# A change to a kernel

A Trainium2 kernel in raw Bass. Each change is traced through the code before it is run; then its result is given, and at the end why.

## The inputs

From the reference program:

~~~python
D_MODEL = 2048
BATCH = 1
SEQ = 256
DEPTH = 1
SGU_WIDTH = D_MODEL // 2
SGU_CHUNK = 128
SGU_GROUPS = 8
SGU_GROUP_DIM = SGU_WIDTH // SGU_GROUPS
HY_WIDTH = D_MODEL // 2
HY_ORDER = 2
HY_SHORT = 3
HY_EMB = 33
HY_BANDS = (HY_EMB - 1) // 2
HY_FILTER_HIDDEN = 64
HY_DIRS = 2
HY_DECAY_TARGET = 1e-2
HY_FAST_DECAY = 0.3
HY_SLOW_DECAY = 1.5
HY_FILTER_INIT_SCALE = 0.05
N_BRANCHES = 2
D_FF = 4 * D_MODEL
IN_WIDTH = 2 * SGU_WIDTH + (HY_ORDER + 1) * HY_WIDTH + N_BRANCHES * D_MODEL
N_MOD = 6
DEEPNORM_ALPHA = (2.0 * DEPTH) ** 0.25
DEEPNORM_BETA = (8.0 * DEPTH) ** -0.25
LN_EPS = 1e-5
DEPTH_2 = 2
N_MIXERS = 4
WIDTH = D_MODEL
EPS = 1e-6
CONV_WIDTH = 31
HG_HEAD_DIM = 128
HG_HEADS = WIDTH // HG_HEAD_DIM
HG_CHUNK = 64
DA_HEAD_DIM = 128
DA_HEADS = WIDTH // (2 * DA_HEAD_DIM)
DA_V_DIM = 2 * DA_HEAD_DIM
ROPE_THETA = 500000.0
ROPE_DIM = DA_HEAD_DIM // 4
Q_BLOCK = 128
FN_GROUPS = 8
FN_GROUP_DIM = WIDTH // FN_GROUPS
N_CONV = len(range(0, DEPTH_2, N_MIXERS))
def setup_inputs(seed=0):
    out = dict(first_inputs(seed))
    for name, value in second_inputs(seed + 1).items():
        if name != "x":
            out[name + "_2"] = value
    return out
def setup_inputs(seed=0):
    import zlib
    import numpy as np
    out = dict(_drawn_inputs(seed))
    spreads = {}
    factors = {'b_ada': 5.045,
     'b_in': 8.0,
     'sgu_ln_g': 8.0,
     'sgu_ln_b': 41.454,
     'sgu_b': 8.0,
     'hy_conv_b': 8.0,
     'hy_w1': 5.436,
     'hy_b1': 8.0,
     'hy_w2': 4.649,
     'hy_b2': 8.0,
     'hy_freq': 8.0,
     'hy_w3': 4.556,
     'b_o': 5.813,
     'b_m1': 8.0,
     'b_m2': 5.63,
     'conv_norm_2': 3.957,
     'conv_dw_b_2': 2.985,
     'conv_ln_g_2': 5.181,
     'conv_ln_b_2': 5.761,
     'hgrn_o_norm_2': 46.968,
     'hgrn_norm_2': 3.548,
     'hgrn_lb_fwd_2': 3.014,
     'hgrn_lb_bwd_2': 3.115}
    for name, (base, spread) in spreads.items():
        noise = np.random.default_rng([zlib.crc32(name.encode()), seed]).standard_normal(out[name].shape)
        drawn = base * np.exp(spread * noise) if base else spread * noise
        out[name] = __import__('jax').numpy.asarray(drawn.astype(out[name].dtype))
    for name, factor in factors.items():
        out[name] = (out[name] * factor).astype(out[name].dtype)
    return out
~~~

## The kernel

This version passes the check below. Parts that the changes do not touch are left out, as marked.

~~~python
import math
from collections import deque
from contextlib import ExitStack
import numpy as np
import concourse.bass as bass
from concourse import mybir
F32 = mybir.dt.float32
F32R = mybir.dt.float32r
U8 = mybir.dt.uint8
ACT = mybir.ActivationFunctionType
ALU = mybir.AluOpType
P = 128
T = 256
D = 2048
ALPHA = 2.0 ** 0.25
RING = 4
NSPLIT = 4
NTRIPLE = 9
NEARLY = 3
ZH, ZU, ZV, ZG = 16, 0, 8, 40
def columns():
    at, off = {}, 0
    for name, n in (("c", 16), ("b_ada", 96), ("b_in", 72), ("sgu_ln_g", 8), ("sgu_ln_b", 8),
                    ("hy_conv_w", 72), ("hy_conv_b", 24), ("hy_skip", 16), ("b_o", 16),
                    ("ln1_g", 16), ("ln1_b", 16), ("b_m1", 64), ("b_m2", 16), ("ln2_g", 16), ("ln2_b", 16),
                    ("conv_norm_2", 16), ("conv_dw_2", 31 * 16), ("conv_dw_b_2", 16), ("conv_ln_g_2", 16),
                    ("conv_ln_b_2", 16), ("hgrn_norm_2", 16), ("hgrn_lb_fwd_2", 32), ("hgrn_lb_bwd_2", 32),
                    ("hgrn_o_norm_2", 1)):
        at[name] = (off, n)
        off += n
    return at, off
COLS, NCOLS = columns()
def shape_constants():
    f = np.float32
    L = T
# ... lines 36 to 60 left out
class Program:
    def __init__(self, nc, sem):
        self.nc = nc
        self.sem = sem
        self.queue = {e: [] for e in ("PE", "ACT", "DVE", "POOL", "SP")}
        self.now = {}
        self.count = {}
        self.phase("p0")
    def phase(self, name):
        for e in ("PE", "ACT", "DVE", "POOL"):
            self.now[e] = self.sem(f"{name}_{e}")
            self.count[self.now[e].name] = 0
    def op(self, engine, fn, *waits, signal=True):
        token = None
        if signal:
            s = self.now[engine]
            self.count[s.name] += 1
            token = (s, self.count[s.name])
        self.queue[engine].append((flat(waits), fn, token and (token[0], 1)))
        return token
    def dma(self, engine, sem, out, in_, *waits):
        self.count[sem.name] = self.count.get(sem.name, 0) + 16
        token = (sem, self.count[sem.name])
        self.queue[engine].append((flat(waits), lambda e: e.dma_start(out, in_), (sem, 16)))
        return token
    def emit(self, engine, eng):
        known = {}
        for waits, fn, inc in self.queue[engine]:
            for s, v in waits:
                if known.get(s.name, 0) < v:
                    eng.wait_ge(s, v)
                    known[s.name] = v
            if fn is None:
                continue
            ins = fn(eng)
            if inc:
                ins.then_inc(*inc)
def flat(waits):
    out = []
    for w in waits:
        if w is None:
            continue
        if isinstance(w, list):
            out += flat(w)
        else:
            out.append(w)
    return out
def build(nc, d, out):
    ctx = ExitStack()
    with ctx:
        _build(nc, ctx, d, out)
def _build(nc, ctx, d, out):
    def sb(name, shape, dt=F32):
        return ctx.enter_context(nc.sbuf_tensor(name, shape, dt))
    def sem(name):
        return ctx.enter_context(nc.semaphore(name))
# ... lines 117 to 121 left out
    with nc.sbuf_tensor("Ah", [P, 16, T], F32R) as Ah, nc.sbuf_tensor("Al", [P, 16, T], F32R) as Al:
        pass
    AF = sb("AF", [P, 2, 4096])
    with nc.sbuf_tensor("Bh", [P, 32, T], F32R) as Bh, nc.sbuf_tensor("Bl", [P, 32, T], F32R) as Bl:
        pass
    BF = sb("BF", [P, 64, T])
    XR = sb("XR", [P, 16, T])
    vec = sb("vec", [P, NCOLS])
    mod = sb("mod", [P, 96])
    ident = sb("ident", [P, P])
    ones = sb("ones", [P, 3, P])
    masks = sb("masks", [P, 8, P], U8)
    tmpA = [sb(f"tmpA{i}", [P, T]) for i in range(4)]
    misc = sb("misc", [P, 5760])
    ps = [ctx.enter_context(nc.psum_tensor(f"ps{i}", [P, 512], F32)) for i in range(8)]
    def col(name, i=0):
        o = COLS[name][0] + i
        return vec[:, o:o + 1]
    s_const = sem("s_const")
    s_scr = [sem(f"s_scr{i}") for i in range(2)]
    maskf = misc[:, 2048:3072].rearrange("p (a b) -> p a b", a=8)
    for dst, name in ((vec, "vec"), (ident, "k_ident")):
        k_tok = dma("SP", s_const, dst[:], d[name])
    for j, n in enumerate((1.0, 1.0 / 1024, 1.0 / 2048)):
        t_ones = op("DVE", lambda e, j=j, n=n: e.memset(ones[:, j, :], n))
    KC = [k_tok, t_ones]
    order = []
    def stream(name, n, parts=(0, 1)):
        for part in parts:
            order.append((name, n, part))
# ... lines 152 to 184 left out
    def load():
        while ring_free and st["dma"] < len(order):
            j = st["dma"]
            name, n, part = order[j]
            i, freed = ring_free.popleft()
            slot_of[j] = i
            arrived[j] = dma("SP", s_ring[i], ring[i][:], d[name][n][:, 8 * part:8 * part + 8, :], freed)
            st["dma"] += 1
    def split_upto(i):
        while st["split"] <= min(i, len(order) - 1):
# ... lines 195 to 200 left out
            freed = half_free.get(h - NSPLIT)
            t1 = op("ACT", lambda e, hi=hi, src=src: e.copy(hi[:], src), arrived[h], freed)
            t2 = op("DVE", lambda e, hi=hi, lo=lo, src=src: e.tensor_tensor(lo[:], src, hi[:].bitcast(F32), ALU.subtract),
                    arrived[h], t1, freed)
# ... lines 205 to 211 left out
    def run_later(part):
        if part == 0:
            todo = list(later)
            del later[:]
            for f in todo:
                f()
            for g in tasks:
                next(g, None)
        for g in list(ticks):
            if next(g, 0) == 0:
                ticks.remove(g)
    def flush():
        while later:
            todo = list(later)
            del later[:]
            for f in todo:
                f()
    def mm_block(dst, kind, rhs, first, last, *waits, halves_of=(0, 1), hold=None):
        tok = None
        for part in halves_of:
# ... lines 232 to 237 left out
            def tile(k, h=h, part=part, hi=hi, lo=lo, last_half=last_half):
                xh, xl, xw = rhs(8 * part + k)
                w0 = [half_ready[h], xw, list(waits)] if k == 0 else [xw]
                s0 = first and part == halves_of[0] and k == 0
                for n, (a, x) in enumerate(((hi, xh), (hi, xl), (lo, xh))):
                    t = op("PE", lambda e, a=a, x=x, s=s0 and n == 0, z=last_half and k == 7 and n == 2:
                           e.matmul(dst, a[:, k, :], x, start=s, stop=z),
                           w0 if n == 0 else [], signal=(k == 7 and n == 2))
                if k == 7:
                    half_free[h] = st["done"] = t
                return t
# ... lines 249 to 255 left out
    def split_operand(hi, lo, src, *waits, low="POOL"):
        t1 = op("ACT", lambda e: e.copy(hi, src), *waits)
        t2 = op(low, lambda e: e.tensor_tensor(lo, src, hi.bitcast(F32), ALU.subtract), t1)
        return [t1, t2]
    main_free = [None, None, None]
    st["bank"] = 0
    def bank():
        st["bank"] = (st["bank"] + 1) % 3
        return st["bank"]
    tmp_free = [None] * 4
    st["tmp"] = 0
    def tmp():
        st["tmp"] = (st["tmp"] + 1) % 4
        return st["tmp"]
    def lagged(hi, lo, ready, low, *free):
        pend = []
        def high(i, x, t):
            pend[i][2] = op("ACT", lambda e: e.copy(hi(i), tmpA[x][:]), t, *free)
        def rest(i, x, t):
            ready[i] = tmp_free[x] = [t, op(low(i), lambda e: e.tensor_tensor(
                lo(i), tmpA[x][:], hi(i).bitcast(F32), ALU.subtract), t, *free)]
        def push(i, x, t):
            pend.append([i, x, t])
            if i >= 1:
                high(*pend[i - 1])
            if i >= 2:
                rest(*pend[i - 2])
            if i == 15:
                high(*pend[15])
                rest(*pend[14])
                rest(*pend[15])
        return push
    Ahi, Alo = lambda i: Ah[:, i, :], lambda i: Al[:, i, :]
    def Bop(ready, base=0):
        return lambda k: (Bh[:, base + k, :], Bl[:, base + k, :], ready[base + k])
    def Aop(ready):
        return lambda k: (Ah[:, k, :], Al[:, k, :], ready[k])
# ... lines 293 to 295 left out
    t_cond = op("DVE", lambda e: e.tensor_tensor(cnd[:], condx, vec[:, COLS["c"][0]:COLS["c"][0] + 16], ALU.mult), t)
    ada = {"n": 0, "at": 0, "read": {}, "last": {}, "mod": None}
    s_ada = [sem(f"s_ada{i}") for i in range(8)]
    ada_slots = [AF[:, (2 + i) // 4, (2 + i) % 4 * 1024:(2 + i) % 4 * 1024 + 1024] for i in range(6)]
# ... lines 300 to 302 left out
    def ada_load():
        j = ada["at"]
        if j >= 192:
            return
        i = j % len(ada_slots)
        ada_here[j] = dma("SP", s_ada[i], ada_slots[i], d["w_ada"][j // 2].rearrange("p a b -> p (a b)")[
            :, 1024 * (j % 2):1024 * (j % 2) + 1024], ada_free[i])
        ada["at"] += 1
    def ada_add(acc):
        j = ada["n"]
# ... lines 313 to 322 left out
        if k == 15:
            g = j // 16
            def reduce():
                bk = bank()
                for c in range(8):
                    tp = op("PE", lambda e, c=c: e.matmul(ps[bk][:, c:c + 1], acc[:, c * P:c * P + P], ones[:, 0, 0:1],
                                                          start=True, stop=True), t, main_free[bk], KC, signal=c == 7)
                ada["read"][id(acc)] = tp
                o = COLS["b_ada"][0] + 8 * g
                main_free[bk] = ada["mod"] = op("DVE", lambda e: e.tensor_tensor(
                    mod[:, 8 * g:8 * g + 8], ps[bk][:, 0:8], vec[:, o:o + 8], ALU.add), tp, KC)
            later.append(reduce)
    def ada_next(acc, upto):
        if ada["n"] < upto:
            ada_load()
            ada_add(acc)
# ... lines 339 to 352 left out
    def filter_loads(names):
        for name in names:
            dst = {"k_dft": dft, "k_feats": feats, "hy_w1": w1, "hy_w2": w2, "hy_b": hb, "hy_w3": w3,
                   "k_window": win}[name]
            fw[name] = dma("SP", s_f[name], dst, d[name], t_cond if name == "k_dft" else None)
    kscr = nc.dram_tensor("kscr", [2, 4, P, 1024], F32, kind="Internal").ap()
    TWO_PI = 2.0 * math.pi
# ... lines 360 to 362 left out
    MAGIC = 12582912.0
    def sine_layer(dst, pre, bcol, *waits):
        t = op("DVE", lambda e: e.tensor_scalar(ha, pre, hb[:, bcol:bcol + 1], hb[:, 2:3], ALU.add, ALU.mult), *waits)
        rel = t
        t = op("DVE", lambda e: e.tensor_scalar(hn, ha, 1.0 / TWO_PI, MAGIC, ALU.mult, ALU.add), t)
        t = op("DVE", lambda e: e.tensor_scalar(hn, hn, MAGIC, None, ALU.subtract), t)
        for c in (C1, C2, C3):
            t = op("DVE", lambda e, c=c: e.scalar_tensor_tensor(ha, hn, -c, ha, ALU.mult, ALU.add), t)
        t = op("DVE", lambda e: e.tensor_scalar(ha, ha, 3.1415925, -3.1415925, ALU.min, ALU.max), t)
        return op("ACT", lambda e: e.activation(dst, ha, ACT.Sin), t), rel
    def filters():
        t = op("PE", lambda e: e.matmul(ps[4][0:64, 0:256], w1, feats, start=True, stop=True),
               [fw[n] for n in ("hy_w1", "k_feats", "hy_w2", "hy_b")])
        yield
        t, rel = sine_layer(h1, ps[4][0:64, 0:256], 0, t, fw["hy_b"])
        yield
        yield
        t = op("PE", lambda e: e.matmul(ps[4][0:64, 0:256], w2, h1, start=True, stop=True), t, rel)
        yield
        t2, rel = sine_layer(h2, ps[4][0:64, 0:256], 1, t)
        yield
        yield
        free = [None, rel, None]
# ... lines 386 to 388 left out
        def windowed():
            t, tt, n, b, u = pend.pop(0)
            free[u] = op("DVE", lambda e: e.tensor_tensor(
                hw[:, tt, n * 512:n * 512 + 512], ps[b][:], win[:, tt, (n % 2) * 512:(n % 2) * 512 + 512],
                ALU.mult), t, fw["k_window"])
            done.append(free[u])
        for tt in range(2):
            for n in range(8):
                b = 3 + i % 3
                t = op("PE", lambda e, tt=tt, n=n, b=b: e.matmul(ps[b][:], h2[:, tt * P:tt * P + P],
                                                                 w3[:, n * 512:n * 512 + 512], start=True, stop=True),
                       t2, free[i % 3], fw["hy_w3"])
                if pend:
# ... lines 402 to 410 left out
        for c in range(4):
            for tt in range(2):
# ... lines 413 to 417 left out
                tb = op("POOL", lambda e, f=f, g=g: e.tensor_tensor(f, f, g, ALU.add), ta)
                tc = op("ACT", lambda e, g=g, tm=tm: e.copy(g, tm), tb)
                hsd[c // 2] += [tb, tc]
                over.append(tc)
# ... lines 422 to 424 left out
        free = [list(free)] * 3
        i = 0
        for o in range(2):
            for q in range(4):
                u = (4 * o + q) % 2
                parts = []
                for ri in range(2):
                    b = 3 + i % 3
                    for m in range(2):
                        for tt in range(2):
                            src = hw[:, tt, ri * 2048 + o * 1024 + q * 256:ri * 2048 + o * 1024 + q * 256 + 256]
                            t = op("PE", lambda e, b=b, m=m, tt=tt, ri=ri, src=src: e.matmul(
                                ps[b][:, m * 256:m * 256 + 256], dft[:, 2 * ri + tt, m * P:m * P + P], src,
                                start=tt == 0, stop=tt == 1), [hsd[o], free[i % 3], fw["k_dft"]] if m + tt == 0 else [],
                                signal=(m + tt == 2))
                    free[i % 3] = op("ACT", lambda e, b=b, u=u, ri=ri: e.copy(
                        ksb[:, u, ri * 512:ri * 512 + 512], ps[b][:]), t, kfree[u], done[-1])
                    parts.append(free[i % 3])
# ... lines 443 to 453 left out
    for j in range(64):
        if ada["at"] < 64:
            ada_load()
        if j == 1:
# ... lines 458 to 508 left out
    BI = lambda n: col("b_in", n)
    filt_free = filters.done
    def conv_chain(i, src, taps, dst, bias_ap, *waits):
        w = [col("hy_conv_w", 24 * j + i) for j in range(3)]
        t = op("DVE", lambda e: e.tensor_scalar(dst, src[:, 0:256], w[0], bias_ap, ALU.mult, ALU.add), *waits)
        for j in (1, 2):
            t = op("DVE", lambda e, j=j: e.scalar_tensor_tensor(dst, src[:, j:j + 256], w[j], dst, ALU.mult, ALU.add), t)
        return t
# ... lines 517 to 523 left out
    def hyena():
# ... lines 525 to 527 left out
        for o in range(2):
            for q in range(4):
                tk = dma("POOL", s_k, khat, kscr[o, q], filters.stored, filters.done, k_free, t_h_all)
                for tt in range(2):
                    for c in range(2):
                        t = op("PE", lambda e, tt=tt, c=c, q=q: e.transpose(
                            ps[4][:, tt * 256 + c * P:tt * 256 + c * P + P], zh(2 * q + c)[:, tt * P:tt * P + P],
                            ident[:]), [zh_ready[2 * q], zh_ready[2 * q + 1], bfree[4], KC], signal=tt + c == 2)
                bfree[4] = t_ut = op("ACT", lambda e: e.copy(ut.rearrange("p a c -> p (a c)"), ps[4][:]), t, ut_free)
                yield
                toks = []
                for ri in range(2):
                    for m in range(2):
                        for tt in range(2):
                            t = op("PE", lambda e, ri=ri, m=m, tt=tt: e.matmul(
                                ps[5 + ri][:, m * 256:m * 256 + 256], dft[:, 2 * ri + tt, m * P:m * P + P],
                                ut[:, tt, :], start=tt == 0, stop=tt == 1), [t_ut, bfree[5 + ri], fw["k_dft"]],
# ... lines 545 to 558 left out
                for ch in range(2):
                    n = 0
                    for m in range(2):
                        for y, base in ((yr, 4), (yi, 6)):
                            t = op("PE", lambda e, ch=ch, m=m, y=y, base=base, n=n: e.matmul(
                                ps[7][:, ch * 256:ch * 256 + 256], y[:, m * 256 + ch * P:m * 256 + ch * P + P],
                                dft[:, base + m, :], start=n == 0, stop=n == 3), [a, c, bfree[7]], signal=n == 3)
# ... lines 566 to 580 left out
    def ln_mean(i, n, row, tile, bankap, ready, free, out):
        out["mean"] = op("PE", lambda e: e.matmul(bankap, ones[:, row, :], tile, start=i == 0, stop=i == n - 1),
                         ready, KC, free)
    sm = sb("sm", [P, 16])
    t_eps = [op("DVE", lambda e, j=j, v=v: e.memset(sm[:, j:j + 1], v)) for j, v in enumerate((1e-5, 1e-6))]
    def square_sums(bk, i, n, row, sq, *waits):
        return op("PE", lambda e: e.matmul(ps[bk][:, 0:256], ones[:, row, :], sq, start=i == 0, stop=i == n - 1), *waits)
    def rsqrt_rows(bk, scale, eps, dst, *waits):
        eps = sm[:, 0:1] if eps == 1e-5 else sm[:, 1:2]
        t = op("ACT", lambda e: e.activation(dst, ps[bk][:, 0:256], ACT.Sqrt, scale=scale, bias=eps), t_eps, *waits)
        yield
        rsqrt_rows.done = op("DVE", lambda e: e.reciprocal(dst, dst), t)
    def layer_norm(group, tiles, n, gs, row, eps, sq, stat, mean, vb, t_mean, ready, var_free, after):
        sqf = [None, None]
        subs = []
        for g in range(n // gs):
# ... lines 597 to 601 left out
            subs.append(ts)
            tq = op("ACT", lambda e, ap=ap, sa=sa: e.activation(sa.rearrange("p (a b) -> p a b", a=gs), ap, ACT.Square),
                    ts, sqf[g % 2])
            for i in range(gs):
                t = square_sums(vb, g * gs + i, n, row, sa[:, i * T:i * T + T], tq, var_free)
            sqf[g % 2] = t
            if (g * gs) % 4 == 0:
# ... lines 609 to 625 left out
    def sgu():
        vn = {}
        def after(i, t):
            vn[i] = op("DVE", lambda e: e.tensor_scalar(vv(i), vv(i), col("sgu_ln_g", i), col("sgu_ln_b", i),
                                                        ALU.mult, ALU.add), t)
        t_mu = op("ACT", lambda e: e.copy(statb[:, 0:256], ps[3][:, 0:256]), vstat["mean"])
        yield from layer_norm(lambda g: vv(g).unsqueeze(1), vv, 8, 1, 1, 1e-5, sgu_sq,
                              statb[:, 256:512], statb[:, 0:256], 3, t_mu, v_ready, t_mu, after)
# ... lines 634 to 638 left out
        for g in range(9):
            if g < 8:
# ... lines 641 to 643 left out
                for n in range(2):
                    t = op("PE", lambda e, g=g, n=n: e.transpose(ps[3][:, n * P:n * P + P],
                                                                 vv(g)[:, n * P:n * P + P], ident[:]), vn[g], bf)
                t_cp = op("ACT", lambda e: e.copy(sgu_sq[0], ps[3][:, 0:256]), t, t_mm.get(g - 1),
                          layer_norm.stat_free)
                yield
                for n in range(2):
                    t2 = op("PE", lambda e, n=n, g=g: e.matmul(ps[3][:, 256 + n * P:256 + n * P + P], vt[n], wst[g % 2],
                                                               start=True, stop=True), t_cp, tw)
                t_mm[g] = t2
                x = tmp()
# ... lines 655 to 664 left out
    for i, n in enumerate(n_in):
        bk = bank()
        dst = ps[bk][:, 0:256]
        t = mm_block(dst, "w_in", Aop(h_ready), True, True, main_free[bk])
        if ZH <= n < ZH + 24:
            j = n - ZH
# ... lines 671 to 706 left out
    for k in range(17):
        if k < 16:
            src, w = (uu(k), u_ready[k]) if k < 8 else (zh(k - 8), zh_ready[k - 8])
            ab_hi[k] = src, w, op("ACT", lambda e, k=k, src=src: e.copy(Ah[:, k, :], src), w, t_in_done)
        if k >= 1:
            src, w, t1 = ab_hi[k - 1]
# ... lines 713 to 717 left out
    for n in range(16):
        bk = bank()
        ya, yb = ps[bk][:, 0:256], ps[bk][:, 256:512]
        mm_block(ya, "w_ab", Aop(ab), True, True, main_free[bk], halves_of=(0,))
        t = mm_block(yb, "w_ab", Aop(ab), True, True, halves_of=(1,))
        x, y = tmp(), tmp()
        t1 = op("DVE", lambda e, x=x, ya=ya, n=n: e.tensor_tensor(tmpA[x][:], ya, gate(n), ALU.mult), t, g_ready[n],
# ... lines 725 to 757 left out
    def mean_later(n, free, tile=xt, ready=xr_ready):
        later.append(lambda: ln_mean(n, 16, 2, tile(n), mean_ap, ready[n], free, lnst))
# ... lines 760 to 771 left out
    def after1(i, t):
        x = tmp()
        if i % 2:
            t1 = op("DVE", lambda e: e.tensor_scalar(tmpA[x][:], XR[:, i, :], gp[:, i:i + 1], gp[:, 16 + i:17 + i],
                                                     ALU.mult, ALU.add), t, t_gp, tmp_free[x])
        else:
            t1 = op("ACT", lambda e: e.activation(tmpA[x][:], XR[:, i, :], ACT.Identity, scale=gp[:, i:i + 1],
                                                  bias=gp[:, 16 + i:17 + i]), t, t_gp, tmp_free[x])
        xr_ready[i] = t1
        push1(i, x, t1)
# ... lines 782 to 784 left out
    def late_gain():
        for i in range(16):
            xr_ready[i] = op("POOL", lambda e, i=i: e.tensor_scalar(XR[:, i, :], XR[:, i, :], col("ln1_g", i),
                                                                    col("ln1_b", i), ALU.mult, ALU.add), xr_ready[i])
            yield
# ... lines 790 to 792 left out
    for half in range(2):
        r_ready = {}
        for n in range(32):
            bk = bank()
            dst = ps[bk][:, 0:256]
            t = mm_block(dst, "w_m1", Aop(a_ready), True, True, main_free[bk])
            x = tmp()
            t = op("ACT", lambda e, x=x, dst=dst, n=n, half=half: e.activation(
                tmpA[x][:], dst, ACT.Relu, bias=col("b_m1", 32 * half + n)), t, tmp_free[x])
            main_free[bk] = t
            t = op("DVE", lambda e, x=x: e.tensor_tensor(tmpA[x][:], tmpA[x][:], tmpA[x][:], ALU.mult), t)
            r_ready[n] = tmp_free[x] = split_operand(Bh[:, n, :], Bl[:, n, :], tmpA[x][:], t, b_free)
            ada_next(acc2, 192)
        flush()
        if half == 0:
            del tasks[:]
            for i in range(2):
                ring_free.append((RING + i, ada_free[i]))
            t_gb2 = op("DVE", lambda e: e.tensor_tensor(gb[:, 16:32], mod[:, 80:96], vec[:, bm2:bm2 + 16], ALU.mult),
                       ada["mod"])
        for n in range(16):
            rhs = [Bop(r_ready, 0), Bop(r_ready, 16)]
            residual("w_m2", rhs, n, 2, mod[:, 80 + n:81 + n], gb[:, 16 + n:17 + n] if half == 0 else None,
                     ALPHA if half == 0 else 1.0, xr_ready[n], t_gb2)
            if half:
                mean_later(n, layer_norm.mean_free)
        b_free = st["done"]
    flush()
    def square(i, ready, free):
        k = i % 2
        tq = op("ACT", lambda e: e.activation(lsq[0][:, k * T:k * T + T], XR[:, i, :], ACT.Square), ready,
                square.free[k])
        square.free[k] = lnst["mean"] = square_sums(7, i, 16, 2, lsq[0][:, k * T:k * T + T], tq, free)
    square.free = [None, None]
    def rms(gain, ready, a_free):
        for _ in rsqrt_rows(7, 1.0, 1e-6, rstd, lnst["mean"], layer_norm.stat_free):
            pass
        t = rms.bank_free = rsqrt_rows.done
        made = {}
        push = lagged(Ahi, Alo, made, lambda i: "POOL" if i % 3 == 1 else "DVE", a_free)
        for i in range(16):
            x = tmp()
            t2 = op("DVE", lambda e, i=i, x=x: e.scalar_tensor_tensor(tmpA[x][:], XR[:, i, :], col(gain, i),
                                                                    rstd, ALU.mult, ALU.mult), t,
                    tmp_free[x], ready[i])
            push(i, x, t2)
        return made
    def after2(i, t):
        xr_ready[i] = op("ACT", lambda e: e.activation(XR[:, i, :], XR[:, i, :], ACT.Identity, scale=col("ln2_g", i),
                                                       bias=col("ln2_b", i)), t)
        square(i, xr_ready[i], layer_norm.mean_free)
    for _ in layer_norm(xg, xt, 16, 4, 2, 1e-5, lsq, rstd, mean_ap, 6, lnst["mean"], xr_ready,
                        layer_norm.var_free, after2):
        pass
    pr.phase("p6")
    a_ready = rms("conv_norm_2", xr_ready, b_free)
    cpad = [misc[:, 2048 + 288 * i:2048 + 288 * i + 286] for i in range(2)]
    cacc = [misc[:, 2624 + 256 * i:2880 + 256 * i] for i in range(2)]
    pacc = [misc[:, 3136 + 256 * i:3392 + 256 * i] for i in range(2)]
    NTMP = 6
    ptmp = [misc[:, 3648 + 256 * i:3904 + 256 * i] for i in range(NTMP)]
    pt_free = [None] * NTMP
    st["pt"] = 0
    NPOOL = 14
    cz = [op("DVE", lambda e, i=i, c=c: e.memset(cpad[i][:, c:c + 15], 0.0), xr_ready[15]) for i in range(2)
          for c in (0, 271)]
    cz += [rms.bank_free]
    cp_free = [None, None]
    y_ready, sz_ready = {}, {}
    def taps(n, tv):
        cp, ca, pa, o = cpad[n % 2], cacc[n % 2], pacc[n % 2], BF[:, n, :]
        tap = lambda j: col("conv_dw_2", 16 * j + n)
        free = cp_free[n % 2]
        nd = 31 - NPOOL
        acc = {}
        tp = None
        steps = 6
        for step in range(steps):
            for j in range(nd + NPOOL * step // steps, nd + NPOOL * (step + 1) // steps):
                y, w = pa, [tv, free]
                if tp is not None:
                    st["pt"] = (st["pt"] + 1) % NTMP
                    y, w = ptmp[st["pt"]], [tv, pt_free[st["pt"]]]
                t1 = op("ACT", lambda e, y=y, j=j: e.activation(y, cp[:, j:j + 256], ACT.Copy, scale=tap(j)), w)
                if tp is None:
                    tp = t1
                else:
                    tp = pt_free[st["pt"]] = op("POOL", lambda e, y=y: e.tensor_tensor(pa, pa, y, ALU.add), t1, tp)
            for j in range(nd * step // steps, nd * (step + 1) // steps):
                if j == 0:
                    acc[0] = op("DVE", lambda e: e.tensor_scalar(o, cp[:, 0:256], tap(0), col("conv_dw_b_2", n),
                                                                 ALU.mult, ALU.add), tv, b_free)
                elif j == 1:
                    acc[1] = op("DVE", lambda e: e.tensor_scalar(ca, cp[:, 1:257], tap(1), None, ALU.mult), tv, free)
                else:
                    a = ca if j % 2 else o
                    acc[j % 2] = op("DVE", lambda e, a=a, j=j: e.scalar_tensor_tensor(
                        a, cp[:, j:j + 256], tap(j), a, ALU.mult, ALU.add), acc[j % 2])
            if step == steps - 1:
                ta = op("DVE", lambda e: e.tensor_tensor(o, o, ca, ALU.add), acc[0], acc[1])
                y_ready[n] = cp_free[n % 2] = op("POOL", lambda e: e.tensor_tensor(o, o, pa, ALU.add), ta, tp)
            yield
        yield
        yield
        ln_mean(n, 16, 2, o, mean_ap, y_ready[n], rms.bank_free, lnst)
    c_ready = {}
    def conv_norm():
        for _ in range(4):
            yield
        yield from layer_norm(lambda g: BF[:, 4 * g:4 * g + 4, :], lambda i: BF[:, i, :], 16, 4, 2, 1e-6, lsq,
                              rstd, mean_ap, 6, lnst["mean"], y_ready, layer_norm.var_free,
                              c_ready.__setitem__)
    for n in n_cv:
        bk = bank()
        dst = ps[bk][:, 0:256]
        t = mm_block(dst, "conv_w_in_2", Aop(a_ready), True, True, main_free[bk])
        if 16 <= n < 32:
            xb = tmp()
            t_sig = op("ACT", lambda e, xb=xb, dst=dst: e.activation(tmpA[xb][:], dst, ACT.Sigmoid), t, tmp_free[xb])
            main_free[bk] = t_sig
        elif n < 16:
            t = op("DVE", lambda e, cp=cpad[n % 2], dst=dst, xb=xb: e.tensor_tensor(cp[:, 15:271], dst, tmpA[xb][:],
                                                                                  ALU.mult),
                   t, t_sig, cp_free[n % 2], cz)
            main_free[bk] = tmp_free[xb] = t
            ticks.append(taps(n, t))
        else:
            xs = tmp()
            t = op("ACT", lambda e, xs=xs, dst=dst: e.activation(tmpA[xs][:], dst, ACT.Sigmoid), t, tmp_free[xs])
            main_free[bk] = tmp_free[xs] = sz_ready[n - 32] = op("DVE", lambda e, n=n, xs=xs, dst=dst: e.tensor_tensor(
                BF[:, n - 16, :], tmpA[xs][:], dst, ALU.mult), t, b_free)
            if n == 32 + NTRIPLE + 1:
                ticks.append(conv_norm())
    for g in ticks:
        for _ in g:
            pass
    del ticks[:]
    t_cv_done = st["done"]
    y_norm = c_ready
    c_ready = {}
    push = lagged(lambda i: Bl[:, i, :], lambda i: Bl[:, 16 + i, :], c_ready, lambda i: "POOL" if i % 3 == 1 else "DVE",
                  b_free)
    made = {}
    for i in range(18):
        if i < 16:
            x = tmp()
            made[i] = x, op("ACT", lambda e, i=i, x=x: e.activation(
                tmpA[x][:], BF[:, i, :], ACT.Silu, scale=col("conv_ln_g_2", i), bias=col("conv_ln_b_2", i)), y_norm[i],
                tmp_free[x])
        if 1 <= i <= 16:
            x, t = made[i - 1]
            t = op("DVE", lambda e, i=i - 1, x=x: e.tensor_tensor(tmpA[x][:], tmpA[x][:], BF[:, 16 + i, :], ALU.mult), t,
                   sz_ready[i - 1])
            push(i - 1, x, t)
    def add_to_x(n, dst, t):
        return op("DVE", lambda e: e.tensor_tensor(XR[:, n, :], XR[:, n, :], dst, ALU.add), t, xr_ready[n])
    def add_residual(kind, rhs, n):
        bk = bank()
        dst = ps[bk][:, 0:256]
        t = mm_block(dst, kind, rhs, True, True, main_free[bk])
        main_free[bk] = xr_ready[n] = add_to_x(n, dst, t)
    a_ready = {}
    push8 = lagged(Ahi, Alo, a_ready, lambda i: "DVE", t_cv_done)
    def next_operand(n):
        square(n, xr_ready[n], [layer_norm.mean_free, layer_norm.var_free])
        x = tmp()
        push8(n, x, op("ACT", lambda e: e.activation(tmpA[x][:], XR[:, n, :], ACT.Copy, scale=col("hgrn_norm_2", n)),
                       xr_ready[n], tmp_free[x]))
    for n in range(16):
        add_residual("conv_w_out_2", lambda k: (Bl[:, k, :], Bl[:, 16 + k, :], c_ready[k]), n)
        later.append(lambda n=n: next_operand(n))
    flush()
    t_co_done = st["done"]
    pr.phase("p8")
    for _ in rsqrt_rows(7, 1.0, 1e-6, rstd, lnst["mean"], layer_norm.stat_free):
        pass
    t_rms = rsqrt_rows.done
    lbt = misc[:, 512:640]
    t_lb = []
    for k, name in enumerate(("hgrn_lb_fwd_2", "hgrn_lb_bwd_2")):
        o = COLS[name][0]
        dif = misc[:, 640 + 16 * k:656 + 16 * k]
        t = op("DVE", lambda e, o=o, dif=dif: e.tensor_tensor(dif, vec[:, o + 16:o + 32], vec[:, o:o + 16],
                                                              ALU.subtract), t_co_done)
        for s, sign in enumerate((1.0, -1.0)):
            t_lb.append(op("ACT", lambda e, k=k, s=s, sign=sign, dif=dif: e.activation(
                lbt[:, 32 * k + 16 * s:32 * k + 16 * s + 16], dif, ACT.Sigmoid, scale=sign), t))
    one_row = misc[:, 768:1024]
    t_one = op("DVE", lambda e: e.memset(one_row, 1.0), t_co_done)
    ecum = [[misc[:, 2200 + 260 * (2 * u + k):2200 + 260 * (2 * u + k) + 257] for k in range(2)] for u in range(2)]
    t_e0 = [op("DVE", lambda e, u=u, k=k: e.memset(ecum[u][k][:, 0:1], 0.0), t_co_done) for u in range(2)
            for k in range(2)]
    szb = [misc[:, 3400:3656], misc[:, 3656:3912], misc[:, 0:256]]
    osq = [misc[:, 4000 + 256 * u:4256 + 256 * u] for u in range(2)]
    ost = [misc[:, 4600 + 256 * u:4856 + 256 * u] for u in range(2)]
    oraw = [misc[:, 5120 + 256 * u:5376 + 256 * u] for u in range(2)]
    sig = [misc[:, 1024:1536], misc[:, 1536:2048]]
    slot = lambda u, i, n=1: BF[:, (16 if u == 0 else 48) + i:(16 if u == 0 else 48) + i + n, :].rearrange(
        "p a b -> p (a b)")
    z_free = [t_rms] * 3
    free = {(n, u): t_co_done for n in ("k", "q", "i", "e", "E", "o") for u in range(2)}
    sig_free = t_co_done
    bank_last = {b: t_rms for b in (3, 4, 5, 6, 7)}
    o_ready = {}
    halvings = (128, 64, 32, 16, 8, 4, 2, 1, 0)
    def head(hd, r):
        u = hd % 2
        q, vf = slot(u, 0), slot(u, 4)
        kk = [slot(u, 1), slot(u, 2)]
        E = [slot(u, 6, 2), slot(u, 8, 2)]
        Kp = [slot(u, 10 + i) for i in range(3)]
        Qp = [slot(u, 13 + i) for i in range(3)]
        A = slot(u, 4, 2).rearrange("p (a s t) -> p a s t", a=2, s=2)
        V = slot(u, 3)
        e_free = [None, free["E", u]]
        kq_free = [free["q", u]] * 3
        diff, made, score, done = {}, {}, {}, []
        split = lambda ap, h: ap.rearrange("p (n s h) -> p n s h", s=2, h=h)
        def differences(li):
            h, v = halvings[li], li % 2
            nb = T // (2 * h)
            Ev = E[v].rearrange("p (k n s h) -> p k n s h", k=2, s=2, h=h)
            ts = []
            for k in range(2):
                inc = split(ecum[u][k][:, 1 - k:257 - k], h)
                ref = ecum[u][k][:, h:h + 2 * h * (nb - 1) + 1:2 * h] if nb > 1 else ecum[u][k][:, h:h + 1]
                ref = ref.unsqueeze(2).to_broadcast([P, nb, h])
                for s in range(2):
                    a0, a1 = (ref, inc[:, :, s, :]) if s == 0 else (inc[:, :, s, :], ref)
                    ts.append(op("DVE", lambda e, a0=a0, a1=a1, k=k, s=s: e.tensor_tensor(
                        Ev[:, k, :, s, :], a0, a1, ALU.subtract), r["e0"], r["e1"], e_free[v]))
            diff[li] = free["e", u] = ts
        def scaled(li):
            h, w, v = halvings[li], li % 3, li % 2
            if not h:
                t = op("POOL", lambda e: e.tensor_tensor(Kp[w], kk[0], kk[1], ALU.add), r["k0"], r["k1"], kq_free[w])
                made[li] = Kp[w], q, [r["q"], t]
                free["k", u] = [t, made[li - 1][2]]
                return
            Ev = E[v].rearrange("p (k n s h) -> p k n s h", k=2, s=2, h=h)
            t = op("ACT", lambda e: e.activation(E[v], E[v], ACT.Exp), diff[li])
            tq = []
            for dst, src, k, s in ((Kp[w], kk[0], 0, 0), (Kp[w], kk[1], 1, 1), (Qp[w], q, 1, 0), (Qp[w], q, 0, 1)):
                tq.append(op("POOL", lambda e, dst=split(dst, h), src=split(src, h), k=k, s=s: e.tensor_tensor(
                    dst[:, :, s, :], src[:, :, s, :], Ev[:, k, :, s, :], ALU.mult), t, r["q"], r["k0"], r["k1"],
                    kq_free[w]))
            e_free[v] = free["E", u] = tq
            made[li] = Kp[w], Qp[w], tq
        def scores(li):
            h, b = halvings[li], 4 + li % 2
            Ku, Qu, tq = made[li]
            for s in range(2):
                x = 1 - s if h == 128 else s
                t = op("PE", lambda e, s=s, x=x, Ku=Ku, Qu=Qu: e.matmul(
                    ps[b][:, s * P:s * P + P], Ku[:, s * P:s * P + P], Qu[:, x * P:x * P + P], start=True, stop=True),
                    tq, bank_last[b])
            score[li] = kq_free[li % 3] = free["q", u] = t
        def place(li):
            h, b = halvings[li], 4 + li % 2
            if h == 128:
                t = op("ACT", lambda e: e.copy(slot(u, 5), ps[b][:, 0:256]), score[li], free["o", u])
            else:
                mk = masks[:, li - 1, :].unsqueeze(1).to_broadcast([P, 2, P])
                pv = ps[b][:, 0:256].rearrange("p (s t) -> p s t", s=2)
                t = op("DVE", lambda e: e.copy_predicated(A[:, 0, :, :], mk, pv), score[li], t_mask, done, r["v"])
            done.append(t)
            bank_last[b] = t
        t_ln = op("ACT", lambda e: e.activation(E[0], E[0], ACT.Ln), r["f"])
        yield
        for k in range(2):
            r[f"e{k}"] = e_free[0] = op("DVE", lambda e, k=k: e.tensor_tensor_scan(
                ecum[u][k][:, 1:257], one_row, slot(u, 6 + k), 0.0, ALU.mult, ALU.add), t_ln, t_one, t_e0,
                free["e", u])
        LAG = 3
        for step in range(9 + LAG + 2):
            if step == 3:
                for n in range(2):
                    t = op("PE", lambda e, n=n: e.transpose(ps[6][:, n * P:n * P + P], vf[:, n * P:n * P + P],
                                                            ident[:]), r["i"], bank_last[6])
                t_tr = t
            if step == 4:
                r["v"] = bank_last[6] = op("ACT", lambda e: e.copy(V, ps[6][:, 0:256]), t_tr, free["o", u])
            if 0 <= step - LAG - 1 < 9:
                place(step - LAG - 1)
            if 0 <= step - 1 < 9:
                scaled(step - 1)
            if step < 8:
                differences(step)
            if 0 <= step - LAG < 9:
                scores(step - LAG)
            yield
        for tt in range(2):
            for s in range(2):
                t = op("PE", lambda e, tt=tt, s=s: e.matmul(
                    ps[3][:, tt * P:tt * P + P], V[:, s * P:s * P + P],
                    A[:, 0 if s == tt else 1, s, :], start=s == 0, stop=s == 1), r["v"], done, bank_last[3])
        free["o", u] = free["i", u] = t
        yield
        t_sq = op("ACT", lambda e: e.activation(osq[u], ps[3][:, 0:256], ACT.Square), t)
        t_o = bank_last[3] = op("ACT", lambda e: e.copy(oraw[u], ps[3][:, 0:256]), t)
        yield
        t = square_sums(7, 0, 1, 0, osq[u], t_sq, bank_last[7])
        yield
        yield from rsqrt_rows(7, 1.0 / 128, 1e-6, ost[u], t)
        bank_last[7] = t = rsqrt_rows.done
        t = op("DVE", lambda e: e.scalar_tensor_tensor(oraw[u], oraw[u], col("hgrn_o_norm_2"), ost[u], ALU.mult,
                                                       ALU.mult), t, t_o)
        t = z_free[hd % 3] = op("DVE", lambda e: e.tensor_tensor(oraw[u], oraw[u], szb[hd % 3], ALU.mult), t, r["z"])
        yield
        o_ready[hd] = split_operand(Bh[:, hd, :], Bl[:, hd, :], oraw[u], t, t_co_done)
        free["w", u] = o_ready[hd]
    for hd in range(16):
        u = hd % 2
        r = {}
        for part in (1, 2, 4, 0, 3):
            if part == 2:
                dst = ps[bk][:, 256:512]
            else:
                bk = bank()
                dst = ps[bk][:, 0:256]
            t = mm_block(dst, "hgrn_w_in_2", Aop(a_ready), True, True, main_free[bk])
            if part in (1, 2):
                both, bkk = ps[bk][:], bk
            elif part == 4:
                ta = op("DVE", lambda e, both=both: e.tensor_tensor(
                    sig[0].rearrange("p (a b) -> p a b", a=2), both.rearrange("p (a b) -> p a b", a=2),
                    rstd.unsqueeze(1).to_broadcast([P, 2, T]), ALU.mult), t, t_rms, sig_free)
                main_free[bkk] = ta
                zb = szb[hd % 3]
                tz = main_free[bk] = op("DVE", lambda e, dst=dst, zb=zb: e.tensor_tensor(zb, dst, rstd, ALU.mult), t,
                                        t_rms, z_free[hd % 3])
                t1 = op("ACT", lambda e: e.activation(sig[1], sig[0], ACT.Sigmoid, scale=-1.0), ta, sig_free)
                t0 = op("ACT", lambda e: e.activation(sig[0], sig[0], ACT.Sigmoid), ta, t1)
                x = tmp()
                t2 = op("ACT", lambda e, x=x, zb=zb: e.activation(tmpA[x][:], zb, ACT.Sigmoid), tz, tmp_free[x])
                r["f"] = []
                for k in range(2):
                    lb = lbt[:, 32 * k + hd:32 * k + hd + 1]
                    om = lbt[:, 32 * k + 16 + hd:32 * k + 17 + hd]
                    w = sig[0][:, 256 * k:256 * k + 256]
                    t = op("DVE", lambda e, w=w, lb=lb, om=om: e.tensor_scalar(w, w, om, lb, ALU.mult, ALU.add), t0, t_lb)
                    r["f"].append(op("DVE", lambda e, w=w, u=u, k=k: e.tensor_scalar(
                        slot(u, 6 + k), w, 2.0 ** -64, None, ALU.max), t, free["E", u]))
                for k in range(2):
                    om = lbt[:, 32 * k + 16 + hd:32 * k + 17 + hd]
                    sig_free = r[f"k{k}"] = op("DVE", lambda e, u=u, k=k, om=om: e.tensor_scalar(
                        slot(u, 1 + k), sig[1][:, 256 * k:256 * k + 256], om, None, ALU.mult), t1, free["k", u], t_lb)
                r["z"] = tmp_free[x] = op("POOL", lambda e, x=x, zb=zb: e.tensor_tensor(zb, tmpA[x][:], zb, ALU.mult),
                                          t2, tz)
                ticks.append(head(hd, r))
            else:
                n = "q" if part == 0 else "i"
                r[n] = main_free[bk] = op("DVE", lambda e, dst=dst, u=u, part=part: e.tensor_tensor(
                    slot(u, 0 if part == 0 else 4), dst, rstd, ALU.mult), t, t_rms, free[n, u],
                    free["o", u] if n == "i" else None)
    s_out = sem("s_out")
    outs = []
    held = []
    for n, part in n_out:
        if n < NEARLY:
            dst = ps[n][:, 0:256]
            mm_block(dst, "hgrn_w_out_2", Bop(o_ready), part == 0, part == 1, main_free[n], halves_of=(part,),
                     hold=held if part else None)
            if (n, part) == (NEARLY - 1, 1):
                while ticks:
                    run_later(1)
                for m, finish in enumerate(held):
                    main_free[m] = xr_ready[m] = add_to_x(m, ps[m][:, 0:256], finish())
        elif part:
            st["bank"] = n % 3 - 1
            add_residual("hgrn_w_out_2", Bop(o_ready), n)
        if part and n % 2 == 1 and n >= NEARLY:
            a = 0 if n == 3 else n - 1
            outs.append(dma("SP", s_out, out[:, a:n + 1, :], XR[:, a:n + 1, :], [xr_ready[i] for i in range(a, n + 1)]))
    pr.queue["SP"].append(([outs[-1]], None, None))
    assert st["use"] == len(order) and ada["n"] == 192
    block = ctx.enter_context(nc.Block())
    @block.sync
    def _(eng):
        pr.emit("SP", eng)
    @block.gpsimd
    def _(eng):
        pr.emit("POOL", eng)
    @block.scalar
    def _(eng):
        pr.emit("ACT", eng)
    @block.vector
    def _(eng):
        pr.emit("DVE", eng)
    @block.tensor
    def _(eng):
        pr.emit("PE", eng)
_BLOCKS = ("w_in", "w_o", "w_m1", "w_m2", "conv_w_in_2", "conv_w_out_2", "hgrn_w_in_2", "hgrn_w_out_2")
def _blocks(w):
    k, n = w.shape
    return np.ascontiguousarray(w.reshape(k // D, 16, P, n // P, P).transpose(3, 0, 2, 1, 4)).reshape(-1, P, 16, P)
def _layout(inputs):
    a = {n: np.asarray(v) for n, v in inputs.items()}
    o = {n: _blocks(a[n][0]) for n in _BLOCKS}
    o["w_ada"] = np.ascontiguousarray(a["w_ada"][0].reshape(8, 2, P, 12, 1024).transpose(3, 0, 2, 1, 4)).reshape(
        96, P, 16, P)
    o["w_ab"] = _blocks(np.concatenate([a["w_branch_a"][0], a["w_branch_b"][0]], axis=0))
    cols = []
    for name, (_, n) in COLS.items():
        cols.append(np.asarray(a[name]).reshape(n, P).T)
    o["vec"] = np.ascontiguousarray(np.concatenate(cols, axis=1))
    o["x"] = np.ascontiguousarray(a["x"][0].reshape(T, 16, P).transpose(2, 1, 0)).reshape(P, 16 * T)
    o["sgu_w"] = np.ascontiguousarray(a["sgu_w"][0].transpose(2, 0, 1)).reshape(P, 8 * P)
    o["sgu_b"] = np.ascontiguousarray(a["sgu_b"][0])
    o["hy_w1"] = np.ascontiguousarray(a["hy_w1"][0])
    o["hy_w2"] = np.ascontiguousarray(a["hy_w2"][0])
    o["hy_w3"] = np.ascontiguousarray(a["hy_w3"][0])
    o["hy_b"] = np.ascontiguousarray(np.stack([a["hy_b1"][0], a["hy_b2"][0], a["hy_freq"][0]], axis=1))
    o.update(shape_constants())
    return o
def kernel(**inputs):
    import concourse.bacc as _bacc
    from concourse.bass_utils import run_bass_kernel_spmd as _run
    arrays = _layout(inputs)
    nc = _bacc.Bacc("TRN2", target_bir_lowering=False, num_devices=1)
    d = {n: nc.dram_tensor("in_" + n, v.shape, mybir.dt.from_np(v.dtype), kind="ExternalInput").ap()
         for n, v in arrays.items()}
    out = nc.dram_tensor("out_0", (P, 16, T), F32, kind="ExternalOutput").ap()
    build(nc, d, out)
    r = _run(nc, [{"in_" + n: v for n, v in arrays.items()}], core_ids=[0])
    got = r.results[0]["out_0"]
    return np.ascontiguousarray(got.transpose(2, 1, 0)).reshape(1, T, D)
~~~

## The check

Each version is built for the chip and then run in the instruction-level simulator with its race detector on. The run must end, and the outputs must be finite and agree with the reference within bounds. A version can fail by a data race, a semaphore race, a deadlock, NaN or inf, wrong values, a read of memory that it has not written, or a refusal by the build. The simulator fills memory that was never written with NaN and refuses most reads of bytes that still belong to an earlier tile.

## Change 1, to the kernel above

~~~diff
--- before.py
+++ after.py
@@ -992,7 +992,8 @@
     z_free = [t_rms] * 3
     free = {(n, u): t_co_done for n in ("k", "q", "i", "e", "E", "o") for u in range(2)}
     sig_free = t_co_done
-    bank_last = {b: t_rms for b in (3, 4, 5, 6, 7)}
+    bank_last = {b: t_rms for b in (3, 6, 7)}
+    score_free = [t_rms] * 4
     o_ready = {}
     halvings = (128, 64, 32, 16, 8, 4, 2, 1, 0)
     def head(hd, r):
@@ -1039,24 +1040,24 @@
             e_free[v] = free["E", u] = tq
             made[li] = Kp[w], Qp[w], tq
         def scores(li):
-            h, b = halvings[li], 4 + li % 2
+            h, b, at = halvings[li], li % 4, ps[4 + li % 2][:, li // 2 % 2 * 256:li // 2 % 2 * 256 + 256]
             Ku, Qu, tq = made[li]
             for s in range(2):
                 x = 1 - s if h == 128 else s
                 t = op("PE", lambda e, s=s, x=x, Ku=Ku, Qu=Qu: e.matmul(
-                    ps[b][:, s * P:s * P + P], Ku[:, s * P:s * P + P], Qu[:, x * P:x * P + P], start=True, stop=True),
-                    tq, bank_last[b])
+                    at[:, s * P:s * P + P], Ku[:, s * P:s * P + P], Qu[:, x * P:x * P + P], start=True, stop=True),
+                    tq, score_free[b])
             score[li] = kq_free[li % 3] = free["q", u] = t
         def place(li):
-            h, b = halvings[li], 4 + li % 2
+            h, b, at = halvings[li], li % 4, ps[4 + li % 2][:, li // 2 % 2 * 256:li // 2 % 2 * 256 + 256]
             if h == 128:
-                t = op("ACT", lambda e: e.copy(slot(u, 5), ps[b][:, 0:256]), score[li], free["o", u])
+                t = op("ACT", lambda e: e.copy(slot(u, 5), at), score[li], free["o", u])
             else:
                 mk = masks[:, li - 1, :].unsqueeze(1).to_broadcast([P, 2, P])
-                pv = ps[b][:, 0:256].rearrange("p (s t) -> p s t", s=2)
+                pv = at.rearrange("p (s t) -> p s t", s=2)
                 t = op("DVE", lambda e: e.copy_predicated(A[:, 0, :, :], mk, pv), score[li], t_mask, done, r["v"])
             done.append(t)
-            bank_last[b] = t
+            score_free[b] = t
         t_ln = op("ACT", lambda e: e.activation(E[0], E[0], ACT.Ln), r["f"])
         yield
         for k in range(2):
~~~

### Trace

1. The diff, hunk by hunk.
 - State: `bank_last` loses keys 4 and 5. `score_free = [t_rms] * 4` is new, one token per 256-column half of PSUM banks 4 and 5.
 - `scores(li)`: the slot index becomes `li % 4`. The target is `at`, bank `4 + li % 2`, columns from `li // 2 % 2 * 256`. The PE waits on `score_free[b]`.
 - `place(li)`: the same `at` is read, by ACT for h == 128 and by DVE otherwise. The token is stored in `score_free[b]`.

2. Names and keys. The remaining uses of `bank_last` in `head` are 3 (`V` by `A` products), 6 (transposes) and 7 (`square_sums`), and all three keys remain. `score_free` is a list in the enclosing scope, changed by item, so the nested functions reach it. `at` is local to each call of `scores` or `place`, so the lambdas bind the right slice. No KeyError or late binding arises.

3. Slots by hand, li = 0..8:
 - li 0: bank 4, columns 0:256, token 0
 - li 1: bank 5, 0:256, token 1
 - li 2: bank 4, 256:512, token 2
 - li 3: bank 5, 256:512, token 3
 - li 4: bank 4, 0:256, token 0
 - li 7: bank 5, 256:512, token 3
 - li 8: bank 4, 0:256, token 0

 Token and half correspond one to one. A 256-column fp32 half is 1 KiB, so two fill the 2 KiB bank exactly. No access leaves the tensor.

4. Operand rules. `at[:, s * P:s * P + P]` is a [128,128] fp32 output inside one bank. `at.rearrange("p (s t) -> p s t", s=2)` gives [128,2,128], as the old `pv` did. ACT and DVE may read PSUM. Nothing here invites a refusal.

5. Does a second `start=True` in one bank spoil the other half? The Trainium skill (PSUM page) states that `first_mm` clears the bits of the whole bank over the written quadrants and leaves the data alone. Each score product is one matmul with `start=True, stop=True`, and nothing accumulates later, so half 0 keeps its values while half 1 is written. Closed by `start=True, stop=True`.

6. Are the same bytes overwritten too early? `scores(4)` waits on `score_free[0]`, set by `place(0)`. The loop emits `place(step - 4)` before `scores(step - 3)`: `place(0)` at step 4, `scores(4)` at step 7. The token is already the new one, and byte reuse is ordered.

7. Is the bank, rather than the byte range, still protected? The old `scores(li)` waited on `bank_last[4 + li % 2]`, which was `place(li - 2)`. The new one waits on `place(li - 4)`. Case li = 3:
 - `scores(1)` at step 4 writes bank 5, 0:256.
 - `place(1)` at step 5 is a DVE `copy_predicated` reading bank 5, 0:256.
 - `scores(3)` at step 6 writes bank 5, 256:512, waiting on `tq` of level 3 and `score_free[3]`, which is the previous head's `place(7)`, or `t_rms` for head 0.

 The last token says nothing about this head's `place(1)`.

8. Does `tq` order it indirectly? `scaled(3)` is emitted at step 4. It needs `diff[3]` (DVE, step 3), the ACT Exp, the `r` tokens and `kq_free[0]`, which is `scores(0)`. `place(1)` enters the DVE queue at step 5, after `differences(3)` and `differences(4)`. A DVE count satisfied by `diff[3]` is lower than that of `place(1)`. `place(1)` itself waits on `score[1]`, `done` and `r["v"]`; none of these points back from `scores(3)`. No path here.

9. Could PE order supply it? The PE queue holds `scores(1)`, `scores(2)`, `scores(3)`. `scores(2)` waits on `tq` of level 2 and `score_free[2]`, neither of which includes `place(1)`. Between ticks the main stream may insert weight matmuls. Their printed waits are `half_ready[h]`, `xw` and the passed `main_free[bk]`. With three banks in rotation, `main_free` comes from evacuations some blocks back. Parts of `mm_block` and `split_upto` are left out, so the exact position of the split tokens in that stretch is not claimed.

10. A stretch without main-stream matmuls settles that. At the end, `while ticks: run_later(1)` advances whatever heads remain with no block between ticks. `run_later(1)` runs neither `later` nor `tasks`. For the levels of the last head run there, PE goes from one `scores` to the next with only the waits of step 7, apart from an older head's tail. How many levels remain then depends on `n_out`, whose construction is not printed, so this supports rather than carries the finding.

11. Does the overlapping older head add an order? A head starts every five blocks, ten halves. If each half gives one tick, the older head is ten ticks ahead. When the younger emits `place(1)` at its seventh tick, the older is at its seventeenth and issues `square_sums`, which waits on the older `t_sq` on ACT, not on this DVE read. Later older-tail work on PE is absent. Head 0 has no older head at all. This does not close levels 3 to 8.

12. Middle and last trips. `scores(5)` writes bank 5, 0:256, and waits on `place(1)`; `place(3)` reads bank 5, 256:512, and is unordered with it. `scores(8)` writes bank 4, 0:256, and waits on `place(4)`; `place(6)` reads bank 4, 256:512, again unordered. For li = 2 the reader is the ACT copy of `place(0)` in bank 4, against the PE write of `scores(2)`.

13. Does touching different columns make this legal? The Trainium skill (PSUM page) says two engines in the same bank and 32-partition quadrant at once raise `PSUM_COLLISION`, even at disjoint columns, and requires guarding by bank and quadrant. Both accesses span all 128 partitions. The suspicion stands as a bank conflict.

14. Head change. The new head's `scores(0)` waits on the old `place(8)`. That DVE op follows the old `place(7)` and waits on it through `done`, so `scores(1)` in bank 5 is safe after it on the PE queue. This boundary closes by `done` and `score_free[0]`; the fault lies within a head.

15. Deadlock: the change only replaces waits by older tokens, all emitted before their waiters, so no cycle appears. Values are right if the bytes are taken alone. The fault expected first is the PE score write against the ACT or DVE read of the other half of the same bank, from li = 2 or 3 of head 0 on. The remaining doubt is whether a hidden wait in the left-out lines happens to order each pair. The forecast is a PSUM bank conflict reported as a race.

Verdict before the run: it fails with a data race (chance of passing: 9 in 100).

### Result

The version failed with a data race.

~~~text
PsumBankConflict: PSUM bank conflict (core 0): PE WRITE(ps4) and the earlier Activation READ(ps4) both use PSUM bank 4, partitions 0-31, and nothing orders them: the earlier instruction is Activation instruction #1398 and engine PE is only synchronized with Activation instructions through #1395.
Prior Instruction I-7927 : ACT TensorCopy wait:S[p8_PE]>=15 out=[dt.float32@BF_set+5376:[[16384, 128], [1, 256]]] in=[dt.float32@ps4_set:[[512, 128], [1, 256]]]  update:S[p8_ACT]++1
Current Instruction I-33017 :  PE Matmult wait:S[p8_POOL]>=13 out=[dt.float32@ps4_set+256:[[512, 128], [1, 128]]] in=[dt.float32@BF_set+7936:[[16384, 128], [1, 128]], dt.float32@BF_set+7168:[[16384, 128], [1, 128]]] start_tensor_calc=True stop_tensor_calc=True tile_size=(128, 128) tile_position=(0, 0)  update:S[p8_PE]++1
~~~

## Why change 1 failed

Another version passed the same check. Against the failing version (the hunks that bear on the fault; one other is left out):

~~~diff
--- before.py
+++ after.py
@@ -992,8 +992,7 @@
     z_free = [t_rms] * 3
     free = {(n, u): t_co_done for n in ("k", "q", "i", "e", "E", "o") for u in range(2)}
     sig_free = t_co_done
-    bank_last = {b: t_rms for b in (3, 6, 7)}
-    score_free = [t_rms] * 4
+    bank_last = {b: t_rms for b in range(3, 8)}
     o_ready = {}
     halvings = (128, 64, 32, 16, 8, 4, 2, 1, 0)
     def head(hd, r):
@@ -1040,24 +1039,24 @@
             e_free[v] = free["E", u] = tq
             made[li] = Kp[w], Qp[w], tq
         def scores(li):
-            h, b, at = halvings[li], li % 4, ps[4 + li % 2][:, li // 2 % 2 * 256:li // 2 % 2 * 256 + 256]
+            h, b = halvings[li], 4 + li % 3
             Ku, Qu, tq = made[li]
             for s in range(2):
                 x = 1 - s if h == 128 else s
                 t = op("PE", lambda e, s=s, x=x, Ku=Ku, Qu=Qu: e.matmul(
-                    at[:, s * P:s * P + P], Ku[:, s * P:s * P + P], Qu[:, x * P:x * P + P], start=True, stop=True),
-                    tq, score_free[b])
+                    ps[b][:, s * P:s * P + P], Ku[:, s * P:s * P + P], Qu[:, x * P:x * P + P], start=True, stop=True),
+                    tq, bank_last[b])
             score[li] = kq_free[li % 3] = free["q", u] = t
         def place(li):
-            h, b, at = halvings[li], li % 4, ps[4 + li % 2][:, li // 2 % 2 * 256:li // 2 % 2 * 256 + 256]
+            h, b = halvings[li], 4 + li % 3
             if h == 128:
-                t = op("ACT", lambda e: e.copy(slot(u, 5), at), score[li], free["o", u])
+                t = op("ACT", lambda e: e.copy(slot(u, 5), ps[b][:, 0:256]), score[li], free["o", u])
             else:
                 mk = masks[:, li - 1, :].unsqueeze(1).to_broadcast([P, 2, P])
-                pv = at.rearrange("p (s t) -> p s t", s=2)
+                pv = ps[b][:, 0:256].rearrange("p (s t) -> p s t", s=2)
                 t = op("DVE", lambda e: e.copy_predicated(A[:, 0, :, :], mk, pv), score[li], t_mask, done, r["v"])
             done.append(t)
-            score_free[b] = t
+            bank_last[b] = t
         t_ln = op("ACT", lambda e: e.activation(E[0], E[0], ACT.Ln), r["f"])
         yield
         for k in range(2):
@@ -1068,11 +1067,11 @@
         for step in range(9 + LAG + 2):
             if step == 3:
                 for n in range(2):
-                    t = op("PE", lambda e, n=n: e.transpose(ps[6][:, n * P:n * P + P], vf[:, n * P:n * P + P],
-                                                            ident[:]), r["i"], bank_last[6])
+                    t = op("PE", lambda e, n=n: e.transpose(ps[3][:, n * P:n * P + P], vf[:, n * P:n * P + P],
+                                                            ident[:]), r["i"], bank_last[3])
                 t_tr = t
             if step == 4:
-                r["v"] = bank_last[6] = op("ACT", lambda e: e.copy(V, ps[6][:, 0:256]), t_tr, free["o", u])
+                r["v"] = bank_last[3] = op("ACT", lambda e: e.copy(V, ps[3][:, 0:256]), t_tr, free["o", u])
             if 0 <= step - LAG - 1 < 9:
                 place(step - LAG - 1)
             if 0 <= step - 1 < 9:
~~~

The rule comes from the Trainium skill's PSUM page and from the message: two engines on one PSUM bank and quadrant must be ordered, even at disjoint columns.

The change guards each 256-column half with its own token. The reported ACT copy writes `BF_set+5376`, which is 21 × 256 and so `slot(0, 5)`: this is `place(0)` reading bank 4, columns 0:256. The PE matmul writes `ps4+256` from `BF_set+7936` and `BF_set+7168`, slots 15 and 12 of u = 0. These are `Qp[2]` and `Kp[2]`, so it is `scores(2)`. Its `p8_POOL>=13` fits head 0: one `r["z"]` plus three levels of four multiplies.

`scores(2)` waits on `tq` and `score_free[2]`, still `t_rms`. The Exp behind that `tq` is queued at step 3 and the copy at step 4, so nothing covers the copy. The original `bank_last[4 + li % 2]` made `scores(2)` wait on `place(0)`.

The repair uses `4 + li % 3` for both `ps[b]` and `bank_last[b]`, so each score bank has one token. Moving the transposes to `ps[3]` with `bank_last[3]` frees bank 6 for this. That is a cure: the bank order is restored.

A chip would be at risk too. The page says such a collision raises status 1004 and mostly gives the reader wrong data; whether the two meet in time was not run.

The trace in hindsight. Steps 7 and 13 decided it: the new token is that of `place(li - 4)`, and disjoint columns do not excuse a shared bank. Step 12 names the reported pair, the ACT copy of `place(0)` against `scores(2)`, and the result settles step 15's "li = 2 or 3" at 2.

Step 11 is false in "at its seventeenth and issues `square_sums`". Steps 0 to 13 take ticks 2 to 15, the output products tick 16, the Square and copy tick 17, and `square_sums` tick 18. It still cannot cover the reported pair, since head 0 has no older head.

Steps 9 and 11 lean on left-out tick and split lines. The result settles that no hidden wait orders this pair; the DVE pairs of steps 7 and 12 are not named by it.

To carry over. When a change packs several results into one PSUM bank with a token per column range, check that each PE write still waits for the last ACT or DVE read of any column of that bank.
